# A change to a kernel

A Trainium2 kernel in raw Bass. Each change is traced through the code before it is run; then its result is given, and at the end why.

## The inputs

From the reference program:

~~~python
D_MODEL = 1024
BATCH = 1
SEQ = 512
DEPTH = 1
DEC_BATCH = 8
DEC_SEQ = 4
PAST_LEN = 2048
PAGE_SIZE = 128
D_MIX = D_MODEL
NSA_WIDTH = D_MIX // 2
GM_WIDTH = D_MIX - NSA_WIDTH
HEAD_DIM = 64
N_HEADS = NSA_WIDTH // HEAD_DIM
N_KV = 2
HPG = N_HEADS // N_KV
KV_WIDTH = N_KV * HEAD_DIM
L_BLK = 64
N_SEL = 16
WINDOW = 512
WIN_QBLK = 128
SEL_QBLK = 16
CMP_HIDDEN = 2 * HEAD_DIM
GM_DIM = 64
GM_GROUPS = GM_WIDTH // GM_DIM
CHUNK = 128
N_EGROUPS = 4
EXPERTS_PER_GROUP = 4
N_EXPERTS = N_EGROUPS * EXPERTS_PER_GROUP
TOP_K = 2
EXPERT_HIDDEN = 512
N_PROJ = NSA_WIDTH + 6 * KV_WIDTH + 3 * N_HEADS + 2 * GM_WIDTH
EPS = 1e-6
NEG_INF = -1e30
kernel_name = 'hymba_gmlp_nsa_hmoe_step'
~~~

The reference program's inputs, by name, type and shape:

~~~text
x_prompt: float32 [1, 512, 1024]
x_sample: float32 [8, 4, 1024]
cache_cmp_kv: float32 [1, 160, 128, 2, 2, 64]
cache_sel_kv: float32 [1, 160, 128, 2, 2, 64]
state_win_kv: float32 [1, 8, 512, 2, 2, 64]
page_table: int32 [8, 16]
norm1_g: float32 [1, 1024]
w_in: float32 [1, 1024, 2328]
pe_cmp: float32 [1, 2, 64, 64]
w_cmp1: float32 [1, 2, 4096, 128]
w_cmp2: float32 [1, 2, 128, 64]
gm_ln_g: float32 [1, 8, 64]
gm_ln_b: float32 [1, 8, 64]
w_spatial: float32 [1, 8, 128, 128]
b_spatial: float32 [1, 8, 128]
out_norm_g: float32 [1, 1024]
w_out: float32 [1, 1024, 1024]
norm2_g: float32 [1, 1024]
w_router_group: float32 [1, 1024, 4]
b_router_group: float32 [1, 4]
w_router_expert: float32 [1, 1024, 16]
b_router_expert: float32 [1, 16]
w_gate_e: float32 [1, 16, 1024, 512]
w_up_e: float32 [1, 16, 1024, 512]
w_down_e: float32 [1, 16, 512, 1024]
final_norm_g: float32 [1024]
~~~

## The kernel

This version passes the check below. Parts that the changes do not touch are left out, as marked.

~~~python
from contextlib import ExitStack
import numpy as np
import concourse.bass as bass
from concourse import mybir
F32 = mybir.dt.float32
I32 = mybir.dt.int32
U32 = mybir.dt.uint32
ALU = mybir.AluOpType
ACT = mybir.ActivationFunctionType
AX = mybir.AxisListType.X
P = 128
D = 1024
KD = D // P
SEQ = 512
NB, NT = 8, 4
NS = NB * NT
TOK = SEQ + NS
PT = SEQ // P
TILES = PT + 1
ROWS = [P] * PT + [NS]
# ... lines 21 to 28 left out
W = 512
GM = 8
# ... lines 31 to 60 left out
CURW = NS
# ... lines 62 to 75 left out
C_QF = C_WS + NS
# ... lines 77 to 85 left out
def constants():
# ... lines 87 to 96 left out
    for hf in range(2):
        token = (hf * HALF + b) * NT + t
        for r in range(P):
            c[token[r], C_SG + hf * P + r] = 1
            c[r, C_SO + (hf * H + head[r]) * NS + token[r]] = 1
# ... lines 102 to 113 left out
    q = np.arange(NS)
    c[:NS, C_WS:C_WS + NS] = (q[:, None] // NT == q // NT) & (q[:, None] <= q)
# ... lines 116 to 125 left out
    c[:, C_CU:C_CU + NS] = np.where(mine & (back >= 0), slope[:, None] * back, BIG)
# ... lines 127 to 134 left out
    earlier = (i[None, :] < i[:, None]).astype(np.float32).reshape(1, -1)
    return c, alibi, np.repeat(earlier, P, 0)
def hybrid_layer(nc, t, o):
    scratch_h2 = nc.dram_tensor("h2_rows", (TOK, D), F32, kind="Internal").ap()
    scratch_x3 = nc.dram_tensor("x3_rows", (TOK + CAP, D), F32, kind="Internal").ap()
    with ExitStack() as ctx:
# ... lines 141 to 143 left out
        def sem(name):
            if name not in sems:
                sems[name] = ctx.enter_context(nc.semaphore(name))
            return sems[name]
# ... lines 148 to 162 left out
        vcp = sb("vcp", [P, W])
# ... lines 164 to 187 left out
        ps = ctx.enter_context(nc.psum_tensor("ps", [P, 8, 512], F32))
        pb = [ps[:, i, :] for i in range(8)]
# ... lines 190 to 194 left out
        vn = vnr[:, :].rearrange("p (i n) -> p i n", i=TILES)
        ov = vn
# ... lines 197 to 208 left out
        wst = tabs[:, 1024:2048].rearrange("p (g n) -> p g n", g=GM)
        lsq = tabs[:, 2048:2560]
        wss = tabs[0:NS, 2560:2816].rearrange("p (g n) -> p g n", g=GM)
        bst = tabs[:, 2816:2824]
        bss = tabs[0:NS, 2824:2832]
# ... lines 214 to 276 left out
        caps = vcp[:, 0:E]
# ... lines 278 to 286 left out
        SUMMED = [[SPREAD.index((i, n)) + 1 for n in range(2)] for i in range(TILES)]
        SUM_BANK = (0, 2, 4, 6, 0)
        NORM_ORDER = (0, 1, 2, 4, 3)
        NORMED = [NORM_ORDER.index(i) for i in range(TILES)]
# ... lines 291 to 294 left out
        four_units = x2[:, PT, 768:768 + NS]
# ... lines 296 to 320 left out
        def expert_units(b, first, eng, last, ahead=None):
            def unit(e, half, par):
                return e, b * E + e, par, b * (E // 2) + half
            def turn(*u):
                if ahead is not None:
                    ahead(*unit(*u))
            turn(0, 0, 0)
            first(*unit(0, 0, 0))
            turn(1, 0, 1)
            first(*unit(1, 0, 1))
            turn(2, 1, 0)
            last(*unit(0, 0, 0))
            first(*unit(2, 1, 0))
            turn(3, 1, 1)
            last(*unit(1, 0, 1))
            with eng.Fori(1, E // 2 - 1) as m:
                first(*unit(2 * m + 1, m, 1))
                turn(2 * m + 2, m + 1, 0)
                last(*unit(2 * m, m, 0))
                first(*unit(2 * m + 2, m + 1, 0))
                turn(2 * m + 3, m + 1, 1)
                last(*unit(2 * m + 1, m, 1))
            last(*unit(E - 2, E // 2 - 1, 0))
            first(*unit(E - 1, E // 2 - 1, 1))
            last(*unit(E - 1, E // 2 - 1, 1))
        def rows_of(g):
            return slice(64 * g, 64 * g + 64)
        def page_numbers(eng, first):
            return [eng.value_load(pages[0:1, first + j:first + j + 1], min_val=0, max_val=NPOOL - 1) for j in range(PAGES)]
        def load_pages(eng, numbers, table, dst, name, part=slice(0, 256)):
            for j, page in enumerate(numbers):
                eng.dma_start(dst[:, 256 * j + part.start:256 * j + part.stop],
                              table[bass.ds(page, 1), :, part].rearrange("o p n -> (o p) n")).then_inc(sem(name), 16)
        KEYS, VALUES = slice(0, 128), slice(128, 256)
# ... lines 355 to 360 stand in the diff
        LAST = len(groups) - 1
        AFTER_SCORES = {5: [("turned", 0, 0)], 6: [("turned", 0, 2)], 19: [("turned", 1, 0)], 20: [("turned", 1, 2)]}
        AFTER_ALL = {0: [("selected", 0, 0)], 1: [("selected", 0, 1)], 2: [("selected", 0, 2)], 3: [("selected", 0, 3)],
                     5: [("turned", 0, 1)], 6: [("turned", 0, 3)], 7: [("values", 0, 0)],
# ... lines 365 to 370 stand in the diff
            return 2 * i + br_ if hs[-1] == HPG - 1 else None
        ORDER = (0, 1, 2, PT, 3)
        block = ctx.enter_context(nc.Block())
        @block.sync
        def _(sp):
            def load(dst, src, name):
                sp.dma_start(dst, src).then_inc(sem(name), 16)
            def w_in(nb):
                a, b = CUT[nb]
                dst = ring[:, WIN_SLOT[nb], WIN_AT[nb]:WIN_AT[nb] + KD * (b - a)].rearrange("p (k n) -> p k n", k=KD)
                load(dst, t["w_in"][:, a:b].rearrange("(k p) n -> p k n", p=P), "ring_in%d" % WIN_SLOT[nb])
            cmp_dst = ring[:, 2:4, :].rearrange("p s n -> p (s n)")
            load(vec[:, 0:KD], t["g1"], "g1_in")
            a, b = CUT[BLK_Q]
            wv = ring[:, WIN_SLOT[BLK_Q], 0:KD * (b - a)].rearrange("p (k n) -> p k n", k=KD)
            for h in range(0, KD, KD // 2):
                load(xr[:, h * TOK:(h + KD // 2) * TOK], t["xT"][:, h * TOK:(h + KD // 2) * TOK], "x_in%d" % (h > 0))
                load(wv[:, h:h + KD // 2, :], t["w_in"][h * P:(h + KD // 2) * P, a:b].rearrange("(k p) n -> p k n", p=P), "wv_in%d" % (h > 0))
            load(pages[:, :], t["pages"], "pages_in")
            load(cst[:, :], t["consts"], "cst_in")
            load(vec[:, KD:2 * KD], t["gout"], "pe_in")
            load(pe[:, :, :], t["pe"], "pe_in")
            load(w2[:, :, :], t["w2"], "pe_in")
            load(g2w, t["g2"].to_broadcast([32, D]), "pe_in")
            load(ring[:, 0:2, :], t["w1"], "pe_in")
            sp.wait_ge(sem("pages_in"), 16)
            load_pages(sp, page_numbers(sp, 0), t["cmp_pages"], cmp_dst, "cmp_in_sp")
# ... lines 398 to 401 left out
            load(tabs[0:NS, 2560:2816], t["ws_s"], "gm_in")
# ... lines 403 to 471 left out
            def up_in_turn(e, n):
# ... lines 473 to 479 left out
                after(sp, "u_mm", {2: 0, 3: 0, 4: 1}.get(n, n - 2))
# ... lines 481 to 497 left out
            sp.wait_ge(sem("mix_used"), ORDER.index(PT) + 1)
# ... lines 499 to 557 left out
            load(gf_quarters, t["gf"].rearrange("o (q n) -> q o n", q=4).to_broadcast([4, NS, 256]), "vectors_in")
# ... lines 559 to 567 left out
        def _(te):
            def mm(out, lhsT, rhs, start=True, stop=True):
                return nc.tensor.matmul(out, lhsT, rhs, start=start, stop=stop)
# ... lines 571 to 579 left out
            def compress(s, between=None):
# ... lines 581 to 593 left out
                for c in range(2):
                    for l in range(32):
                        if between is not None and c == 0 and l == 10:
# ... lines 597 to 613 left out
            def project(n):
                nb, i = divmod(n, TILES)
                a, b = CUT[nb]
                if i == 0 and nb != BLK_Q:
                    te.wait_ge(sem("ring_in%d" % WIN_SLOT[nb]), WIN_LOADS[nb])
                if n >= 4:
                    te.wait_ge(sem("proj_out"), n - 3)
                bank = bank_of(n)
                wv = ring[:, WIN_SLOT[nb], WIN_AT[nb]:WIN_AT[nb] + KD * (b - a)].rearrange("p (k n) -> p k n", k=KD)
                if i == PT:
                    cols = (b - a) // 4
                    for k in range(KD):
                        for j in range(4):
                            ins = mm(bank[NS * j:NS * j + NS, 0:cols], xT[:, k, SEQ:TOK],
                                     wv[:, k, cols * j:cols * j + cols], k == 0, k == KD - 1)
                    ins.then_inc(sem("proj_done"), 1)
                    return
                for k in range(KD):
                    if n == 0:
                        te.wait_ge(sem("xg_ready"), k + 1)
                        te.wait_ge(sem("wv_in%d" % (k >= KD // 2)), 16)
                    ins = mm(bank[:, 0:b - a], xT[:, k, i * P:i * P + P], wv[:, k, :], k == 0, k == KD - 1)
                ins.then_inc(sem("proj_done"), 1)
            def turned(n):
# ... lines 638 to 640 left out
                te.wait_ge(sem("proj_out"), n + 1)
# ... lines 642 to 653 left out
            def small_scores(hf):
                te.wait_ge(sem("qbd_ready"), 1)
                te.wait_ge(sem("comp_ready"), 2)
                te.wait_ge(sem("proj_out"), 4 * TILES)
# ... lines 658 to 727 left out
            def sampled(piece, hf, m):
                if piece == "small":
                    small_scores(hf)
                elif piece == "window":
                    window_scores(hf)
                elif piece == "importance":
                    importance(hf)
                elif piece == "window_turned":
                    window_turned(hf)
                elif piece == "selected":
                    selected_scores(hf, m)
                elif piece == "turned":
                    selected_turned(hf, m)
                else:
                    sampled_values(hf)
            def compressed_scores(c):
                if c == 0:
                    te.wait_ge(sem("pcomp_ready"), 3)
                else:
                    te.wait_ge(sem("pct_out"), 1)
                for k in range(2):
                    at = (2 * c + k) * P
                    out = pb[7][:, 64 * k:64 * k + 64].rearrange("p (g h n) -> p h g n", g=G, h=HPG)
                    for h in range(HPG):
                        ins = mm(out[:, h], qT[:, h, at:at + P], kcp[:, :])
                ins.then_inc(sem("pcs_mm"), 1)
            def compressed_turned(c):
                te.wait_ge(sem("pcp_ready"), c + 1)
# ... lines 756 to 762 stand in the diff
                ins.then_inc(sem("pcv_mm"), 1)
            def scores(s):
# ... lines 765 to 771 stand in the diff
                for h in hs:
                    for g in range(G):
                        at = (h - hs[0]) * n
                        ins = mm(pb[g][:, at:at + n], qT[rows_of(g), h, i * P:i * P + P], kt[rows_of(g), 0:n])
                ins.then_inc(sem("score_mm"), 1)
            def turn_probs(s):
                i, b, hs = groups[s]
# ... lines 779 to 785 stand in the diff
                for g in range(G):
                    for k in range(len(hs)):
                        for m in range(i + 1):
                            at = P * (m * len(hs) + k)
                            ins = nc.tensor.transpose(pb[4 + g][:, at:at + P],
                                                      prob[s % 3][:, g, n * k + P * m:n * k + P * m + P], ident)
                    ins.then_inc(sem("pt_mm"), 1)
            def values(s):
                i, b, hs = groups[s]
                for g in range(G):
                    te.wait_ge(sem("pt_out%d" % g), s + 1)
                pair = 2 * i + b
                if hs[0] == 0:
                    te.wait_ge(sem("pcv_ready"), 4)
                    if pair >= 1:
                        te.wait_ge(sem("oT_ready"), pair)
                n = P * len(hs)
                for m in range(i + 1):
                    for g in range(G):
                        col = 128 + 256 * b + 64 * g
                        ins = mm(pb[6][rows_of(g), P * hs[0]:P * hs[0] + n], kvn[:, m, col:col + 64],
                                 pts[s % 2][:, g, n * m:n * m + n], m == 0, m == i)
                ins.then_inc(sem("pv_mm"), 1)
            def turn_results(pair):
                te.wait_ge(sem("oT_ready"), pair + 1)
                if pair >= 1:
                    te.wait_ge(sem("combined"), pair)
# ... lines 813 to 815 left out
            project(0)
            project(1)
# ... lines 818 to 820 left out
            for j in range(4):
                ins = mm(pb[6][NS * j:NS * j + NS, PT:TILES], sq[0][:, SEQ:TOK], small[:, 0:1])
            ins.then_inc(sem("rs_mm"), 1)
            te.wait_ge(sem("cst_in"), 16)
            for n in range(2, TILES):
                project(n)
# ... lines 827 to 830 left out
            for n in range(TILES, 2 * TILES):
                project(n)
                if n == TILES + 1:
                    position_bias()
                if n > TILES:
                    turned(n - 1)
            compress(1, 2 * TILES - 1)
            for n in range(2 * TILES, 3 * TILES):
                project(n)
                if n > 2 * TILES:
                    turned(n - 1)
            compress(2, 3 * TILES - 1)
            for n in range(3 * TILES, 4 * TILES):
                project(n)
            compress(3)
            project(4 * TILES)
            compress_last()
            te.wait_ge(sem("turn_out"), 3 * TILES)
            te.wait_ge(sem("pcomp_ready"), 1)
            for g in range(G):
                mm(pb[4][64 * g:64 * g + 64, 0:PBLK], w2[:, 0, :], hp[:, 0, PBLK * g:PBLK * (g + 1)])
            for half in range(2):
                ins = mm(pb[4][64 * half:64 * half + 64, 64:128], hrep, w2[:, 1, :])
            ins.then_inc(sem("comp_mm"), 1)
            project(4 * TILES + 1)
            small_scores(0)
            compressed_scores(0)
            window_scores(0)
            project(4 * TILES + 2)
            compressed_turned(0)
# ... lines 861 to 876 stand in the diff
            compressed_values(0)
            def mix_turn(r):
                i = ORDER[r]
                rows = ROWS[i]
                te.wait_ge(sem("mix_ready"), r + 1)
                if r == 0:
                    te.wait_ge(sem("biased"), units_before[LAST + 1])
                else:
                    te.wait_ge(sem("mixT_ready"), 8 * r)
                for k in range(KD):
                    src = (ov, ug)[k // 4][0:rows, i, P * (k % 4):P * (k % 4) + P]
                    ins = nc.tensor.transpose(pb[k // 4][:, P * (k % 4):P * (k % 4) + rows], src,
                                              ident[0:rows, 0:rows])
                ins.then_inc(sem("mix_used"), 1)
            wo = ring[:, 4:6, :].rearrange("p s n -> p (s n)").rearrange("p (k n) -> p k n", k=KD)
            def out_product(r, n):
                i = ORDER[r]
                if n == 0:
                    te.wait_ge(sem("mixT_ready"), 8 * (r + 1))
                    te.wait_ge(sem("ring_in4"), WOUT_LOADS[0])
                    after(te, "x2_ready", 2 * r if i == PT else 2 * r - 3 if r and ORDER[r - 1] == PT else 2 * r - 1)
                else:
                    after(te, "x2_ready", 2 * r)
                if i == PT:
                    for k in range(KD):
                        for q in range(4):
                            ins = mm(pb[5][NS * q:NS * q + NS, 0:256], mixT[r % 2][:, k, 0:NS],
# ... lines 904 to 959 left out
            def router_parts(r):
                rows = ROWS[ORDER[r]]
                te.wait_ge(sem("x2T_ready"), 2 * (r + 1))
                if r == 0:
                    te.wait_ge(sem("combined"), 8)
# ... lines 965 to 1001 left out
            def second_rows_here(n):
                te.wait_ge(sem("in_slot"), TILES + 1)
                mm(pb[5 - n], second_here, h2[0][:, W * n:W * n + W], False, True).then_inc(sem("slot_mm"), 1)
            def tokens_in_slots(r, first=0):
                te.wait_ge(sem("in_slot"), first + r + (3 if first or r == PT else 1))
                rows = ROWS[ORDER[r]]
                last = r == PT and not first
                for k in range(2):
                    ins = mm(pb[1][0:CAP, E * last:E * last + E], in_slot[0:rows, r, k, 0:CAP], slot_of[0:rows, r, k, 0, :],
                             k == 0 and (r == 0 or last), k == 1 and (r == PT or r == PT - 1 and not first))
                if r == PT or r == PT - 1 and not first:
                    ins.then_inc(sem("slot_mm"), 1)
            def weights_in_slots():
                for r in range(TILES):
                    rows = ROWS[ORDER[r]]
                    for k in range(2):
                        ins = mm(pb[7][0:CAP, 128:128 + E], in_slot[0:rows, r, k, 0:CAP],
                                 slot_of[0:rows, r, k, 1, :], r == 0 and k == 0, r == PT and k == 1)
                ins.then_inc(sem("slot_mm"), 1)
            for v in range(LAST + 4):
                if 0 < v <= LAST:
                    scores(v)
                for piece in AFTER_SCORES.get(v, ()):
                    sampled(*piece)
                if 0 <= v - 2 <= LAST:
                    turn_probs(v - 2)
                if v == LAST + 1:
# ... lines 1029 to 1040 stand in the diff
            for hh in range(H):
                for hf in range(2):
                    at = C_SO + (hf * H + hh) * NS
                    ins = mm(pb[3][0:NS, 64 * hh:64 * hh + 64], cst[:, at:at + NS], osm[:, hf, :], hf == 0, hf == 1)
            ins.then_inc(sem("osamp_mm"), 1)
            mix_turn(1)
            out_product(0, 1)
            mix_turn(2)
            out_product(1, 0)
            rows_in_columns(0, 0)
            rows_in_columns(0, 1)
            out_product(1, 1)
            router_parts(0)
            mix_turn(3)
            router_sum(0)
            out_product(2, 0)
            rows_in_columns(1, 0)
            rows_in_columns(1, 1)
            positions(0)
            out_product(2, 1)
            router_parts(1)
            mix_turn(4)
            router_sum(1)
            out_product(3, 0)
            rows_in_columns(2, 0)
            rows_in_columns(2, 1)
            positions(1)
# ... lines 1068 to 1096 left out
            def gate_up(e, n, par, turn, light_done=None, cap=CAP, in_turn=False):
                te.wait_ge(sem("xt_ready"), 2 * n + 2)
                if light_done is None:
# ... lines 1100 to 1325 left out
            def last_expert_spread(i, n, has_own):
                j = SUMMED[i][n] - 1
                te.wait_ge(sem("last_rows"), 2)
                if i == PT and n == 1:
                    te.wait_ge(sem("x3_summed"), 5)
                    te.wait_ge(sem("x3_sq"), SQUARED.index(PT) + 1)
# ... lines 1332 to 1337 left out
                if i == PT:
                    te.wait_ge(sem("x3_summed"), SUMMED[0][0])
                    for q in range(4):
                        ins = mm(bank[NS * q:NS * q + NS, 0:256], rows_of_last[:, SEQ:TOK],
# ... lines 1342 to 1372 left out
        def _(act):
# ... lines 1374 to 1394 left out
            def samples_projected(nb, n, bank):
# ... lines 1396 to 1400 left out
                for j in range(4):
                    r = slice(NS * j, NS * j + NS)
                    if nb >= BLK_V:
                        ins = A((vn, ug)[nb - BLK_V][0:NS, PT, P * j:P * j + P], bank[r, 0:P], ACT.Gelu_apprx_tanh,
                                scale=rtok[r, PT:TILES])
                    elif nb == BLK_Q:
                        g, h = j // 2, 2 * (j % 2)
                        ins = A(stg[0:NS, n % 2, :].rearrange("p (h g d) -> p g h d", h=HPG, g=G)[:, g, h:h + 2],
                                bank[r, 0:P].rearrange("p (h d) -> p h d", h=2), ACT.Copy, scale=rsq[r, PT:TILES])
                    elif nb == BLK_KC:
                        dst = stk[0:NS, 0, P * j:P * j + P] if j < 2 else kvn[0:NS, PT, P * (j - 2):P * (j - 1)]
                        ins = A(dst, bank[r, 0:P], ACT.Copy, scale=rtok[r, PT:TILES])
                    else:
                        keys = min(70 * j + 70, 256) - 70 * j
                        ins = A(kvn[0:NS, PT, 256 + 70 * j:256 + 70 * j + keys], bank[r, 0:keys], ACT.Copy,
                                scale=rtok[r, PT:TILES])
                        if j == 3:
                            ins = A(gates[0:NS, PT, :], bank[r, keys:70], ACT.Copy, scale=rtok[r, PT:TILES])
                ins.then_inc(sem("proj_out"), 1)
            def projected(n):
# ... lines 1421 to 1426 left out
                elif nb >= BLK_V:
                    A((vn, ug)[nb - BLK_V][0:rows, i, :], bank[0:rows, :], ACT.Gelu_apprx_tanh, scale=rtok[0:rows, i:i + 1]).then_inc(sem("proj_out"), 1)
                elif nb == BLK_Q:
# ... lines 1430 to 1435 left out
                    ins.then_inc(sem("proj_out"), 1)
                elif nb == BLK_KC:
# ... lines 1438 to 1440 left out
                    A(kvn[0:rows, i, 0:256], bank[0:rows, 256:512], ACT.Copy, scale=rtok[0:rows, i:i + 1]).then_inc(sem("proj_out"), 1)
                else:
                    A(kvn[0:rows, i, 256:512], bank[0:rows, 0:256], ACT.Copy, scale=rtok[0:rows, i:i + 1])
                    A(gates[0:rows, i, :], bank[0:rows, 256:280], ACT.Copy, scale=rtok[0:rows, i:i + 1]).then_inc(sem("proj_out"), 1)
# ... lines 1445 to 1469 left out
            def sampled(piece, hf, m):
                if piece == "small":
                    compressed_weights(hf)
                elif piece == "window":
                    window_weights(hf)
                elif piece == "importance":
                    importance(hf)
                elif piece == "window_turned":
                    window_turned(hf)
                elif piece == "selected" and m == 3:
                    selected_weights(hf)
                elif piece == "turned":
# ... lines 1482 to 1489 left out
            def exponentials(s):
# ... lines 1491 to 1493 left out
                if hs[0] == 0 and pair >= 4:
                    act.wait_ge(sem("combined"), pair - 3)
# ... lines 1496 to 1526 left out
            act.wait_ge(sem("gate_ready"), 1)
            for n in range(2 * TILES, 3 * TILES):
                projected(n)
            act.wait_ge(sem("proj_out"), 3 * TILES)
            A(gates[:, :, :], gates[:, :, :], ACT.Exp, scale=-1.0).then_inc(sem("gate_exp"), 1)
            compress(2)
            for n in range(3 * TILES, 4 * TILES):
                projected(n)
            act.wait_ge(sem("recip"), 2)
            A(lst, lst, ACT.Sqrt).then_inc(sem("rstd"), 1)
            compress(3)
            for c in range(2):
                A(hp[:, c, :].rearrange("p (g i b) -> p i g b", g=G, i=PT),
                  pb[6 + c][:, 128:144].rearrange("p (i g b) -> p i g b", g=G, i=PT), ACT.Gelu_apprx_tanh,
                  bias=peb[:, c:c + 1]).then_inc(sem("hc_ready"), 1)
            projected(4 * TILES)
            act.wait_ge(sem("comp_mm"), 2)
            for n in range(2):
                ins = nc.scalar.copy(kvn[32 + 32 * n:64 + 32 * n, PT, :], pb[7][32 * n:32 * n + 32, :])
            ins.then_inc(sem("comp_ready"), 1)
            projected(4 * TILES + 1)
            compressed_weights(0)
            compressed_exp(0)
            window_weights(0)
            projected(4 * TILES + 2)
            importance(0)
            projected(4 * TILES + 3)
# ... lines 1554 to 1562 stand in the diff
            def mix_square(i, junk):
                act.wait_ge(sem("mix_sq"), TILES + ORDER.index(i))
                A(junk, ov[0:ROWS[i], i, :], ACT.Square, accum_out=rt[0:ROWS[i], 367 + i:368 + i]).then_inc(sem("mix_sq"), 1)
            def mix_root(part, count):
                act.wait_ge(sem("recip"), count)
                A(part, part, ACT.Sqrt).then_inc(sem("rstd"), 1)
            def mixed(r):
                rows = ROWS[ORDER[r]]
                act.wait_ge(sem("mix_used"), r + 1)
                if r >= 2:
                    act.wait_ge(sem("out_mm"), 2 * (r - 1))
                for k in range(KD):
                    A(mixT[r % 2][:, k, 0:rows], pb[k // 4][:, P * (k % 4):P * (k % 4) + rows],
                      ACT.Copy, scale=vec[:, KD + k:KD + k + 1]).then_inc(sem("mixT_ready"), 1)
            def square_of(r, n):
                i = ORDER[r]
                act.wait_ge(sem("x2_ready"), 2 * r + n + 1)
                after(act, "x2_sq", 2 * r + n)
                A(work[0:ROWS[i], 2560:3072], x2[0:ROWS[i], i, W * n:W * n + W], ACT.Square,
                  accum_out=small[0:ROWS[i], 16 + 2 * i + n:17 + 2 * i + n]).then_inc(sem("x2_sq"), 1)
            def root_of(r):
                i = ORDER[r]
                act.wait_ge(sem("recip"), 5 + r)
                A(small[:, 48 + i:49 + i], small[:, 48 + i:49 + i], ACT.Sqrt).then_inc(sem("rstd"), 1)
            def normed(r):
                i = ORDER[r]
                rows = ROWS[i]
                act.wait_ge(sem("rstd"), 5 + r)
                after(act, "h2_out%d" % (r % 2), 16 * (r // 2))
                A(h2[r % 2][0:rows, :], x2[0:rows, i, :], ACT.Copy, scale=small[0:rows, 48 + i:49 + i]
                  ).then_inc(sem("h2_ready"), 1)
            def rows_cleared():
                act.wait_ge(sem("mix_used"), TILES)
                for n in range(2):
                    A(xe[n].rearrange("p (c n) -> p c n", c=KD), ident[:, None, :].to_broadcast([P, KD, P]), ACT.Copy, scale=0.0).then_inc(sem("osamp_out"), 1)
            def columns_out(r):
                rows = ROWS[ORDER[r]]
                act.wait_ge(sem("x2_turned"), 2 * r + 1)
                after(act, "logit_mm", 2 * r - 1)
                nc.scalar.copy(h2T[:, 0:4, 0:rows],
                               pb[2][:, :].rearrange("p (k n) -> p k n", k=4)[:, :, 0:rows]).then_inc(sem("x2T_ready"), 1)
            for v in range(LAST + 4):
                if v == 1:
                    compressed_out(1)
                for piece in AFTER_SCORES.get(v, ()):
                    sampled(*piece)
                if v <= LAST:
                    exponentials(v)
                if 0 <= v - 2 <= LAST:
# ... lines 1612 to 1629 stand in the diff
            mix_square(PT, work[0:NS, 2560:3072])
            mixed(1)
            act.wait_ge(sem("combined"), 8)
            mix_square(3, work[:, 2560:3072])
            mix_root(norms[:, :, 3:5], 4)
            act.wait_ge(sem("mix_sq"), 2 * TILES)
            square_of(0, 0)
            square_of(0, 1)
            root_of(0)
            act.wait_ge(sem("attn_done"), 1)
            for r in range(1, PT):
                mixed(r + 1)
                columns_out(r - 1)
                normed(r - 1)
                square_of(r, 0)
                square_of(r, 1)
                root_of(r)
            columns_out(3)
            normed(3)
            rows_cleared()
            square_of(4, 0)
            columns_out(4)
            act.wait_ge(sem("slot_mm"), 1)
            A(early_found, pb[1][0:CAP, 0:2], ACT.Copy, bias=EMPTY).then_inc(sem("osamp_out"), 1)
            square_of(4, 1)
            root_of(4)
# ... lines 1656 to 1725 left out
            def squares_and_roots():
# ... lines 1727 to 1743 left out
                def root(i):
                    act.wait_ge(sem("x3_sq"), SQUARED.index(i) + 1)
# ... lines 1746 to 1760 left out
                for q in range(4):
                    act.dma_start(o[1][:, 256 * q:256 * q + 256], pt_quarters[NS * q:NS * q + NS, :]).then_inc(sem("stored"), 16)
# ... lines 1763 to 1771 left out
        def _(dve):
# ... lines 1773 to 1848 left out
            V.tensor_tensor(wst, wst, cst[:, C_TRI:C_TRI + P][:, None, :].to_broadcast([P, GM, P]), ALU.mult
                            ).then_inc(sem("gm_ready"), 1)
            V.tensor_tensor(wss, wss, cst[0:NS, C_WS:C_WS + NS][:, None, :].to_broadcast([NS, GM, NS]), ALU.mult
                            ).then_inc(sem("gm_ready"), 1)
            link(V.memset(lst, 1.0))
            for i in range(TILES):
                rows = ROWS[i]
                dve.wait_ge(sem("proj_out"), BLK_V * TILES + i + 1)
                v = vn[0:rows, i, :].rearrange("p (g d) -> p g d", g=GM)
                mean, var = small[0:rows, 136:144], lst[0:rows, 8 * i:8 * i + 8]
                link(V.tensor_reduce(mean, v, AX, ALU.add))
                link(V.tensor_scalar(mean, mean, 1.0 / HD, None, ALU.mult))
                link(V.tensor_tensor(v, v, mean[:, :, None].to_broadcast([rows, GM, HD]), ALU.subtract))
                s2 = lsq[0:rows, :].rearrange("p (g d) -> p g d", g=GM)
                link(V.tensor_tensor(s2, v, v, ALU.mult))
                link(V.tensor_reduce(var, s2, AX, ALU.add))
            link(V.tensor_scalar(lst, lst, 1.0 / HD, EPS, ALU.mult, ALU.add))
            V.reciprocal(lst, lst).then_inc(sem("recip"), 1)
            dve.wait_ge(sem("rstd"), 2)
            for i in range(TILES):
                rows = ROWS[i]
                v = vn[0:rows, i, :].rearrange("p (g d) -> p g d", g=GM)
                r = lst[0:rows, 8 * i:8 * i + 8]
                link(V.tensor_tensor(v, v, r[:, :, None].to_broadcast([rows, GM, HD]), ALU.mult))
                link(V.tensor_tensor(vn[0:rows, i, :], vn[0:rows, i, :], lng[0:rows, :], ALU.mult))
                link(V.tensor_tensor(vn[0:rows, i, :], vn[0:rows, i, :], lnb[0:rows, :], ALU.add))
# ... lines 1875 to 1887 stand in the diff
                                                 op0=ALU.add, op1=ALU.mult)
                link(ins)
                dve.wait_ge(sem("kv_out"), 32 * TILES + 16)
                dve.sem_inc(sem("gm_done"), 1)
            mc, ms, mw = (small[:, 128 + k:129 + k] for k in range(3))
            lc, ls, lw = (small[:, 131 + k:132 + k] for k in range(3))
            m2 = small[:, 134:135]
            gr = small[:, 136:139]
            lows = small[:, 140:145]
            pc = small[:, 96:128]
            cur = small[:, 0:32]
            imp = small[:, 56:88]
            def ttr(out, a, b, acc, scale=1.0):
                return V.tensor_tensor_reduce(out, a, b, scale, 3.0e38, ALU.add, ALU.min, acc)
            def small_scores(hf):
                if hf == 0:
                    dve.wait_ge(sem("kvc_first"), 16)
                    dve.wait_ge(sem("kvc_out"), 16 * (TILES - 1))
                link(V.memset(cur, BIG))
                link(V.tensor_copy(cur[:, 16 * hf:16 * hf + 16], cst[:, C_CU:C_CU + 16]))
                dve.wait_ge(sem("samp_small"), hf + 1)
                out = pb[SMALL]
                ttr(pc, out[:, 0:32], cst[:, C_SB:C_SB + BLKS], mc).then_inc(sem("cmp_biased"), 1)
                link(ttr(pwin[:, WIN:WINW], out[:, 32:64], cur, m2))
                link(ttr(psel[:, PAST:SELW], out[:, 64:96], cur, lows[:, 4:5]))
                t24 = small[:, 32:56]
                link(V.tensor_tensor(t24, out[:, 96:120], cst[:, C_HM:C_HM + 24], ALU.mult))
# ... lines 1915 to 1962 left out
            def sampled(piece, hf, m):
                if piece == "small":
                    small_scores(hf)
                elif piece == "window":
                    window_scores(hf)
                elif piece == "importance":
                    importance(hf)
                elif piece == "selected":
                    selected_scores(hf, m)
                elif piece == "values":
# ... lines 1973 to 2018 left out
            def combine(pair):
                i, b = divmod(pair, 2)
                dve.wait_ge(sem("probs"), H * (pair + 1))
                if pair == 0:
                    dve.wait_ge(sem("pcv_ready"), 4)
                at = 376 + 8 * (pair % 4)
                ri = rt[:, 152:160]
                link(V.reciprocal(ri, rt[:, at:at + 8]))
                link(V.tensor_tensor(ri, ri, gates[:, i, 8 + 8 * b:16 + 8 * b], ALU.mult))
                dve.wait_ge(sem("o_turned"), pair + 1)
                scaled = pair_scaled
                link(V.tensor_tensor(scaled.rearrange("p (g h d) -> p g h d", g=G, h=HPG),
                                     pb[7][:, :].rearrange("p (h g d) -> p g h d", g=G, h=HPG),
                                     ri.rearrange("p (g h) -> p g h", g=G)[:, :, :, None].to_broadcast([P, G, HPG, HD]),
                                     ALU.mult))
                V.tensor_tensor(ov[:, i, :], ov[:, i, :], scaled, ALU.add).then_inc(sem("combined"), 1)
                dve.wait_ge(sem("combined"), pair + 1)
            dve.wait_ge(sem("hc_ready"), 10)
            V.tensor_copy(hrep.rearrange("p (g h n) -> p g h n", g=G, h=HPG),
                          hp[:, 1, :].rearrange("p (g n) -> p g n", g=G)[:, :, None, :].to_broadcast([P, G, HPG, PBLK])
                          ).then_inc(sem("pcomp_ready"), 1)
            dve.wait_ge(sem("comp_mm"), 2)
            V.tensor_copy(kcs[:, :], pb[6][:, 0:256]).then_inc(sem("comp_ready"), 1)
            dve.wait_ge(sem("comp_mm"), 3)
            link(V.memset(kcp[:, :], 0.0))
            for g in range(G):
                ins = V.tensor_copy(kcp[rows_of(g), PBLK * g:PBLK * g + PBLK], pb[4][rows_of(g), 0:PBLK])
            ins.then_inc(sem("pcomp_ready"), 1)
            link(V.tensor_copy(small[:, 96:160], pb[4][:, 64:128]))
            V.tensor_tensor(vcp[:, :].rearrange("p (h d) -> p h d", h=H),
                            small[:, 96:160][:, None, :].to_broadcast([P, H, HD]),
                            cst[:, C_VM:C_VM + H][:, :, None].to_broadcast([P, H, HD]), ALU.mult
                            ).then_inc(sem("pcomp_ready"), 1)
            dve.wait_ge(sem("pcomp_ready"), 3)
            small_scores(0)
            compressed_biased(0)
            window_scores(0)
            compressed_probs(0)
# ... lines 2057 to 2067 stand in the diff
            def mix_scaled(i):
                rows = ROWS[i]
                for m in range(2):
                    v = (ov, ug)[m][0:rows, i, :]
                    ins = V.tensor_scalar(v, v, norms[0:rows, 1 - m, i:i + 1], None, ALU.mult)
                    if m == 0:
                        link(ins)
                ins.then_inc(sem("mix_ready"), 1)
# ... lines 2076 to 2084 stand in the diff
                    mix_mean(norms[:, :, 0:3])
                if v == LAST:
# ... lines 2087 to 2093 stand in the diff
            dve.wait_ge(sem("mix_sq"), 2 * TILES)
            mix_mean(norms[:, :, 3:5])
            dve.wait_ge(sem("rstd"), 4)
            mix_scaled(PT)
            mix_scaled(3)
            token = rt[:, 500:500 + TILES]
            logits, gmax, turned8 = rt[:, 0:120], rt[:, 120:128], rt[:, 136:144]
            two8, best8 = rt[:, 128:136], rt[:, 180:188]
            mask4, le, turned16 = rt[:, 144:148], rt[:, 148:164], rt[:, 164:180]
            oh = rt[:, 188:268].rearrange("p (i e) -> p i e", e=E)
            run = rt[:, 268:284]
            ge, ex2 = rt[:, 284:304].rearrange("p (i e) -> p i e", e=4), rt[:, 304:309]
            w1c = rt[:, 309:314]
            wk = rt[:, 314:324].rearrange("p (i k) -> p i k", k=2)
            prod = rt[:, 324:356].rearrange("p (k e) -> p k e", k=2)
            pos = rt[:, 440:450].rearrange("p (i k) -> p i k", k=2)
            gsum = rt[:, 450:455]
            second16 = rt[:, 456:472]
            def routing_prepared():
                dve.wait_ge(sem("vectors_in"), 32)
                link(V.memset(work[:, 2240:2520], 0.0))
                V.tensor_reduce(quarter_sum, ident.rearrange("p (q c) -> p c q", q=4)[:, 0:24, :], AX, ALU.add)
                link(V.memset(brg[:, 4:8], -BIG))
                for a, b, n in ((0, 0, 4), (4, 8, E)):
                    V.tensor_tensor(wrg[:, :, b:b + n], wr[:, :, a:a + n],
                                    vec[:, 2 * KD:3 * KD][:, :, None].to_broadcast([P, KD, n]), ALU.mult)
                    ins = V.tensor_copy(brg[:, b:b + n], br[:, a:a + n])
# ... lines 2121 to 2128 left out
            def residual(r, n):
# ... lines 2130 to 2135 left out
                if i == PT:
                    for q in (2 * n, 2 * n + 1):
                        v = x2[0:NS, PT, 256 * q:256 * q + 256]
                        ins = V.tensor_tensor(v, pb[5][NS * q:NS * q + NS, 0:256], v, ALU.add)
# ... lines 2140 to 2450 left out
            def sums_and_norms():
# ... lines 2452 to 2455 left out
                link(V.tensor_copy(same_row.rearrange("p (q m) -> p q m", q=4), four_units[:, None, :].to_broadcast([P, 4, NS])))
# ... lines 2457 to 2494 left out
        def _(po):
# ... lines 2496 to 2510 left out
            for i in range(TILES):
                po.wait_ge(sem("proj_out"), BLK_KC * TILES + i + 1)
# ... lines 2513 to 2515 left out
            for i in range(TILES):
# ... lines 2517 to 2519 left out
                po.wait_ge(sem("proj_out"), BLK_KW * TILES + i + 1)
# ... lines 2521 to 2526 left out
            po.dma_start(o[8], vn[0:NS, PT, :]).then_inc(sem("kv_out"), 16)
# ... lines 2528 to 2619 left out
def _layouts(inp):
    def a(name):
        return np.asarray(inp[name])
    x = np.concatenate([a("x_prompt")[0], a("x_sample").reshape(NS, D)], 0)
    consts, alibi, earlier = constants()
# ... lines 2625 to 2629 left out
    return {
# ... lines 2631 to 2642 left out
        "ws_t": ws.transpose(2, 0, 1).reshape(P, GM * P),
        "ws_s": np.tile(ws[:, :NT, :NT].transpose(2, 0, 1), (NB, 1, NB)).reshape(NS, GM * NS),
# ... lines 2645 to 2654 left out
_OUTS = [(SEQ, D), (NS, D)] + [(SEQ, 256), (NS, 256)] * 3 + [(NS, 512)]
_SHAPES = [(1, SEQ, D), (NB, NT, D)] + [(1, 1, SEQ, 2, G, HD), (1, NB, NT, 2, G, HD)] * 3 + [(1, NB, NT, GM, HD)]
# ... lines 2657 to 2671 left out
~~~

## The check

Each version is built for the chip and then run in the instruction-level simulator with its race detector on. The run must end, and the outputs must be finite and agree with the reference within bounds. A version can fail by a data race, a semaphore race, a deadlock, NaN or inf, wrong values, a read of memory that it has not written, or a refusal by the build. The simulator fills memory that was never written with NaN and refuses most reads of bytes that still belong to an earlier tile.

## Change 1, to the kernel above

~~~diff
--- before.py
+++ after.py
@@ -355,6 +355,7 @@
         def bank_of(n):
             return pb[(0, 1, 4, 5)[n % 4] if n // TILES == BLK_U else n % 4]
         SMALL, STREAM = 3, 2
+        GATED = (2, 3, 4, 5, 6, 7, 0, 1)
         heads_at_once = (4, 2, 1, 1)
         groups = [(i, br_, range(h, h + heads_at_once[i])) for i in range(PT) for br_ in range(2)
                   for h in range(0, HPG, heads_at_once[i])]
@@ -365,6 +366,7 @@
                      8: [("small", 1, 0), ("window", 1, 0)], 10: [("importance", 1, 0)], 11: [("window_turned", 1, 0)],
                      14: [("selected", 1, 0)], 15: [("selected", 1, 1)], 16: [("selected", 1, 2)], 17: [("selected", 1, 3)],
                      19: [("turned", 1, 1)], 20: [("turned", 1, 3)], 21: [("values", 1, 0)]}
+        WEIGHED = {**AFTER_ALL, 8: [], 9: AFTER_ALL[8]}
         units_before = [sum(G * len(hs) for _, _, hs in groups[:s]) for s in range(len(groups) + 1)]
         def pair_ended(s):
             i, br_, hs = groups[s]
@@ -756,7 +758,7 @@
                 nc.tensor.transpose(pb[7][:, 128:256], xc, ident).then_inc(sem("pct_mm"), 1)
             def compressed_values(c):
                 te.wait_ge(sem("pct_out"), 2)
-                te.wait_ge(sem("gm_done"), 3)
+                te.wait_ge(sem("gm_done"), 1)
                 after(te, "pcv_ready", 2 * c)
                 for k in range(2):
                     ins = mm(pb[7 - k][:, :], pcT[c][rows_of(k), :], vcp[rows_of(k), :])
@@ -765,7 +767,7 @@
                 i, b, hs = groups[s]
                 n = P * (i + 1)
                 if s == 0:
-                    te.wait_ge(sem("gm_done"), 1)
+                    te.wait_ge(sem("gm_done"), 2)
                 else:
                     te.wait_ge(sem("biased"), units_before[s])
                 kt = (ksT, kwT)[b]
@@ -779,7 +781,7 @@
                 n = P * (i + 1)
                 te.wait_ge(sem("probs"), units_before[s + 1])
                 if s == 0:
-                    te.wait_ge(sem("gm_done"), 2)
+                    te.wait_ge(sem("gm_done"), 3)
                 else:
                     te.wait_ge(sem("pt_out0"), s)
                     te.wait_ge(sem("pt_out1"), s)
@@ -861,16 +863,17 @@
             importance(0)
             project(4 * TILES + 3)
             compressed_scores(1)
-            project(4 * TILES + 4)
-            te.wait_ge(sem("proj_out"), 5 * TILES)
             te.wait_ge(sem("gm_ready"), 3)
             te.wait_ge(sem("comp_ready"), 2)
             for g in range(GM):
+                ins = mm(pb[6][0:NS, 64 * g:64 * g + 64], wss[:, g, :], vn[0:NS, PT, 64 * g:64 * g + 64])
+            ins.then_inc(sem("gm_mm"), 1)
+            project(4 * TILES + 4)
+            for g in GATED:
+                if g % 2 == 0:
+                    te.wait_ge(sem("proj_out"), 4 * TILES + (5, 2, 3, 4)[g // 2])
                 mm(pb[(0, 1, 4, 5)[g // 2]][:, 256 * (g % 2):256 * (g % 2) + 256], wst[:, g, :], vn[:, 0:PT, 64 * g:64 * g + 64]
                    ).then_inc(sem("gm_mm"), 1)
-            for g in range(GM):
-                ins = mm(pb[6][0:NS, 64 * g:64 * g + 64], wss[:, g, :], vn[0:NS, PT, 64 * g:64 * g + 64])
-            ins.then_inc(sem("gm_mm"), 1)
             compressed_turned(1)
             window_turned(0)
             scores(0)
@@ -1029,12 +1032,12 @@
                     mix_turn(0)
                 if 0 <= v - 3 <= LAST:
                     values(v - 3)
-                if v == 0:
-                    compressed_values(1)
                 if v >= 4 and pair_ended(v - 4) is not None:
                     turn_results(pair_ended(v - 4))
                 for piece in AFTER_ALL.get(v, ()):
                     sampled(*piece)
+                if v == 0:
+                    compressed_values(1)
             out_product(0, 0)
             turn_results(7)
             te.wait_ge(sem("samp_o"), 2)
@@ -1554,9 +1557,10 @@
             projected(4 * TILES + 4)
             compressed_exp(1)
             window_turned(0)
-            act.wait_ge(sem("gm_done"), 3)
             compressed_out(0)
             def gated_square(i):
+                if i == 0:
+                    act.wait_ge(sem("gm_done"), 3)
                 after(act, "mix_sq", i)
                 A(vcp[0:ROWS[i], :], ug[0:ROWS[i], i, :], ACT.Square,
                   accum_out=rt[0:ROWS[i], 362 + i:363 + i]).then_inc(sem("mix_sq"), 1)
@@ -1612,18 +1616,18 @@
                     probs_out(v - 2)
                 if 2 <= v < 2 + TILES:
                     gated_square(v - 2)
-                if v == LAST - 2:
-                    act.wait_ge(sem("combined"), 6)
-                    for i in range(3):
-                        mix_square(i, vcp[:, :])
                 if v == LAST - 1:
                     mix_root(norms[:, :, 0:3], 3)
                 if v == LAST + 1:
                     mixed(0)
                 if v >= 3 and pair_ended(v - 3) is not None:
                     results_out(pair_ended(v - 3), v - 3)
-                for piece in AFTER_ALL.get(v, ()):
+                for piece in WEIGHED.get(v, ()):
                     sampled(*piece)
+                if v == LAST - 2:
+                    act.wait_ge(sem("combined"), 6)
+                    for i in range(3):
+                        mix_square(i, vcp[:, :])
             act.wait_ge(sem("osamp_mm"), 1)
             nc.scalar.copy(ov[0:NS, PT, :], pb[3][0:NS, :]).then_inc(sem("osamp_out"), 1)
             act.wait_ge(sem("osamp_out"), 1)
@@ -1875,13 +1879,15 @@
             dve.sem_inc(sem("gm_ready"), 1)
             def gating(groups_now):
                 for g in groups_now:
-                    dve.wait_ge(sem("gm_mm"), 2 * (g // 2) + 2)
+                    dve.wait_ge(sem("gm_mm"), 2 + GATED.index(g))
+                    dve.wait_ge(sem("proj_out"), 5 * TILES)
                     u = ug[:, 0:PT, 64 * g:64 * g + 64]
                     src = pb[(0, 1, 4, 5)[g // 2]][:, 256 * (g % 2):256 * (g % 2) + 256].rearrange("p (c d) -> p c d", c=PT)
                     ins = V.scalar_tensor_tensor(out=u, in0=src, scalar=bst[:, g:g + 1], in1=u, op0=ALU.add, op1=ALU.mult)
                 ins.then_inc(sem("gm_done"), 1)
             def gating_samples():
-                dve.wait_ge(sem("gm_mm"), GM + 1)
+                dve.wait_ge(sem("gm_mm"), 1)
+                dve.wait_ge(sem("proj_out"), 5 * TILES)
                 for g in range(GM):
                     u = ug[0:NS, PT, 64 * g:64 * g + 64]
                     ins = V.scalar_tensor_tensor(out=u, in0=pb[6][0:NS, 64 * g:64 * g + 64], scalar=bss[:, g:g + 1], in1=u,
@@ -2057,11 +2063,10 @@
             compressed_out(0)
             importance(0)
             compressed_biased(1)
+            gating_samples()
             compressed_probs(1)
-            gating(range(0, 4))
-            gating(range(4, GM))
+            gating((2, 3, 0, 1))
             compressed_out(1)
-            gating_samples()
             def mix_mean(part):
                 link(V.tensor_scalar(part, part, 1.0 / W, EPS, ALU.mult, ALU.add))
                 V.reciprocal(part, part).then_inc(sem("recip"), 1)
@@ -2076,9 +2081,13 @@
             for v in range(LAST + 6):
                 if v <= LAST:
                     bias(v)
+                if v == 0:
+                    gating((4, 5, 6, 7))
+                if v == 5:
+                    combine(0)
                 if 0 <= v - 2 <= LAST:
                     probs_out(v - 2)
-                if v >= 5 and pair_ended(v - 5) is not None:
+                if v > 5 and pair_ended(v - 5) is not None:
                     combine(pair_ended(v - 5))
                 if v == LAST - 1:
                     dve.wait_ge(sem("mix_sq"), TILES + 3)
@@ -2087,7 +2096,7 @@
                     dve.wait_ge(sem("rstd"), 3)
                     for i in range(3):
                         mix_scaled(i)
-                for piece in AFTER_ALL.get(v, ()):
+                for piece in WEIGHED.get(v, ()):
                     sampled(*piece)
             link(V.memset(small[:, 0:64], 1.0))
             dve.sem_inc(sem("attn_done"), 1)
~~~

### Trace

**Step 1. Hunks in order.**
- h1: `GATED = (2, 3, 4, 5, 6, 7, 0, 1)` is a new order of gating groups.
- h2: `WEIGHED` is `AFTER_ALL` with entry 8 moved to 9.
- h3: `compressed_values` waits `gm_done` 1 instead of 3 (banks 6, 7).
- h4: `scores(0)` waits `gm_done` 2 instead of 1 (banks 0, 1).
- h5: `turn_probs(0)` waits `gm_done` 3 instead of 2 (banks 4, 5).
- h6: the sample gating matmuls (bank 6) move before `project(24)`. The prompt gating matmuls follow `GATED`, with a `proj_out` wait per pair. `gm_mm` is renumbered.
- h7: `compressed_values(1)` moves after the `AFTER_ALL` pieces of v=0.
- h8: the ScalarE wait on `gm_done` 3 moves from before `compressed_out(0)` into `gated_square(0)`.
- h9: ScalarE `mix_square` moves to the end of v=19; the pieces use `WEIGHED`.
- h10: `gating` waits `2 + GATED.index(g)` and `proj_out` 25; `gating_samples` waits `gm_mm` 1.
- h11: VectorE runs `gating_samples`, `compressed_probs(1)`, `gating((2,3,0,1))`, `compressed_out(1)`.
- h12: `gating((4,5,6,7))` moves to v=0; `combine(0)` moves before `probs_out(3)`.
- h13: VectorE pieces use `WEIGHED`.

**Step 2. Numbers on `gm_mm` and the banks.** Eight sample matmuls raise it once, to 1. Then g=2,3,4,5,6,7,0,1 raise it to 2,3,4,5,6,7,8,9. `bank_of` for n=20..24 gives banks 0,1,4,5,0. Group pair (2,3) goes to bank 1, used by n=21, and waits `proj_out` 22. Pair (4,5), bank 4, n=22, waits 23. Pair (6,7), bank 5, n=23, waits 24. Pair (0,1), bank 0, n=24, waits 25. Each wait matches the evacuation of the bank's last projection.

**Step 3. Bank 6 written earlier: is an old reader still there?** VectorE's `kcs` copy reads `pb[6][:, 0:256]`, and ScalarE's GELU reads bank 6 before its copy raises `comp_ready`. The retained `te.wait_ge(sem("comp_ready"), 2)` covers both. Most of the small, window and importance code is left out. For the second half those pieces run in the main loop among `values` and `turn_results`, and `SMALL, STREAM = 3, 2` names their banks, so bank 6 is not indicated. `wss` and `vn` are covered by `gm_ready` 3.

**Step 4. Does waiting for `gm_ready` before `project(24)` make a cycle?** Its third increment follows the `vn` normalisation, which needs `rstd` 2. ScalarE gives that after projections up to n=19. VectorE then waits for `proj_out` 25 in `gating_samples`, before `compressed_probs(1)`. ScalarE reaches `projected(24)` before `compressed_exp(1)`, and importance(0) and `compressed_biased(1)` precede the wait on VectorE. No printed cycle. The `kv_out` wait depends on GpSimd code that is partly left out; its printed waits are on projections.

**Step 5. `gm_done` values.** The samples give 1 (after `link` and the `kv_out` wait), groups (2,3,0,1) give 2, groups (4..7) give 3. `compressed_values` needs bank 6 free: 1 suffices. `scores(0)` needs banks 0 and 1: 2 suffices. `turn_probs(0)` needs banks 4 and 5: 3 suffices. At v=0 VectorE's `bias(0)` needs `scores(0)`, which needs only 2, so gating (4..7) is reached.

**Step 6. h8: `ov` is `vn`; can ScalarE overwrite it before the gating matmuls read it?** The body of `compressed_out` is left out, but it presumably follows `pcv_mm`. `compressed_values(0)` stands after every gating matmul on TensorE, and the Trainium skill's TensorE page says matmuls complete in program order. The `vn` store is covered by `kv_out` inside `gm_done` 1. `gated_square` overwrites `vcp` from v=2, after `compressed_out(1)` at v=1 consumed the second product. That closes likewise on `pcv_mm`.

**Step 7. h10: the per-group wait.** The old line was `2 * (g // 2) + 2`: with the old order, groups 0 and 1 both waited for 2, so VectorE read a bank only after both of its matmuls. The new line for g=2 waits `gm_mm` 2: the samples plus g=2 only. The matmul of g=3 writes `pb[1][:, 256:512]` and raises `gm_mm` to 3. VectorE's read for g=2 is `pb[1][:, 0:256]`, same bank, all four quadrants. Does another wait order g=3 before that read? `proj_out` 25 comes from `project(24)`, which precedes both gating matmuls. `compressed_probs(1)` rests on ScalarE's `compressed_exp(1)`, which rests on VectorE and projections; no printed line there implies g=3. The order g=3 → TensorE `compressed_turned(1)` → `compressed_out(1)` comes after this gating on VectorE. Nothing orders them.

The same holds for g=0, which waits for 8 while g=1 (9) writes `pb[0][:, 256:512]`.

The Trainium skill's PSUM page says a TensorE write and a VectorE read on one bank and quadrant collide even at disjoint columns, and that the guard must be by bank × quadrant, not by address. The kernel itself guards that way elsewhere: `compressed_scores(1)` waits `pct_out` 1, although it writes only columns 0:128 of bank 7, away from the transposes at 128:256.

**Step 8. The other groups.** Groups 4..7 run after `compressed_out(1)`, which must follow `pct_mm` from a transpose behind all eight gating matmuls. Those pairs are ordered. The samples are read after the one increment on the last of eight, so bank 6 is ordered too.

**Step 9. h7, h9, h12, h13.** `selected(0,0)` before `compressed_values(1)`: ScalarE acts on selected only at m=3, and `compressed_out(1)` is met at v=1, so no cycle appears. `WEIGHED`: TensorE writes banks 3 and 2 at v=8, VectorE reads at v=9 after `bias(9)`, and importance follows at v=10. Key 9 was empty. The window body is left out; if it were streamed in pieces it could block, but nothing printed says so. `combine(0)` at v=5 needs `turn_results(0)` at TensorE v=4, which needs ScalarE v=3. The guard `v > 5` drops only pair 0. `mix_square` at v=19 needs `combined` 6 (group 13, VectorE v=18), and VectorE's `mix_sq` 8 is asked at v=20. Fine.

**Step 10. Weighing.** Slots, counts and deadlock checks hold on the printed lines. The fault is the lost pair wait: bank 1 (read g=2, write g=3) is met first, then bank 0. In likely timing VectorE is late, since it waits for `proj_out` 25 and `compressed_probs(1)`, so a detector that looks only at real overlap, or only at bytes, may stay silent, and values would be right. A detector that asks for an order per bank reports it. The forecast is a PSUM bank conflict, with a real chance of a pass.

Verdict before the run: it fails with a data race (chance of passing: 40 in 100).

### Result

The version failed with a data race.

~~~text
PsumBankConflict: PSUM bank conflict (core 0): DVE READ(ps) and the earlier PE WRITE(ps) both use PSUM bank 1, partitions 0-31, and nothing orders them: the earlier instruction is PE instruction #702 and engine DVE is only synchronized with PE instructions through #701.
Prior Instruction I-3363 :  PE Matmult out=[dt.float32@ps_set+768:[[4096, 128], [1, 256]]] in=[dt.float32@vnr_set+192:[[2560, 128], [512, 4], [1, 64]], dt.float32@tabs_set+1408:[[4096, 128], [1, 128]]] start_tensor_calc=True stop_tensor_calc=True tile_size=(128, 128) tile_position=(0, 0)  update:S[gm_mm]++1
Current Instruction I-9074 : DVE TensorScalarPtr wait:S[proj_out]>=25 out=[dt.float32@ugr_set+128:[[2560, 128], [512, 4], [1, 64]]] in=[dt.float32@ps_set+512:[[4096, 128], [1, 256]], dt.float32@tabs_set+2818:[[4096, 128], [1, 1]], dt.float32@ugr_set+128:[[2560, 128], [512, 4], [1, 64]]] op0=AluOpType.add reverse0=False op1=AluOpType.mult reverse1=False apply_transpose=False is_tensor_scalar_addr=False is_scalar_tensor_tensor=True is_tensor_tensor_scan=False negate_second_output=False 
~~~

## Trying a fix

Step 7 found it. VectorE's `proj_out` 25 instruction reads `ps` from column 512 for g=2. TensorE's #702 writes column 768 for g=3 in bank 1, and VectorE is synchronized only through #701. Each group must wait for its pair's odd member, which also mends g=0 against g=1 in bank 0.

~~~diff
--- before.py
+++ after.py
@@ -1880,5 +1880,5 @@
             def gating(groups_now):
                 for g in groups_now:
-                    dve.wait_ge(sem("gm_mm"), 2 + GATED.index(g))
+                    dve.wait_ge(sem("gm_mm"), 2 + GATED.index(g | 1))
                     dve.wait_ge(sem("proj_out"), 5 * TILES)
                     u = ug[:, 0:PT, 64 * g:64 * g + 64]
~~~

The waits become 3, 3, 9, 9 and later 5, 5, 7, 7, so both writers of a bank are finished before its first read. TensorE reaches 9 with no wait beyond `proj_out` 25, which VectorE already asks for, so no new cycle arises. The remaining risk is a second fault in left-out bodies: the window pieces VectorE and ScalarE now take at v=9, or the earlier `compressed_out(0)`. A pass is more likely than not. Chance of passing: 78 in 100.

The patched version passed the check.

The pass confirms that waiting for the odd group of each pair orders the matmuls ahead of the reads of their bank, and that no second fault appears in this run; the patched version was not run on a chip. The patch cures the fault. It gives up only the overlap of VectorE's even-group read with its partner's matmul, and mends g=0 as well as g=2. The new `proj_out` waits, the moves and `WEIGHED` stay, though none was tested alone.

## Why change 1 failed

The deciding rule, from the Trainium skill's PSUM page, is to guard by bank and quadrant, not by columns. Before the change `2 * (g // 2) + 2` made both groups of a pair wait for both matmuls of their bank. The page says such an overlap raises `PSUM_COLLISION` and mostly returns wrong data. A chip is therefore exposed whenever the two accesses coincide; how often they would was not measured.

The trace in hindsight. The forecast was right. Step 7 decided it, and step 10's "bank 1 (read g=2, write g=3) is met first" holds.

Some closings rested on left-out bodies: steps 3 and 9 on the small, window and importance code, step 4 on GpSimd code, step 6 on "presumably follows `pcv_mm`", step 8 on `compressed_out(1)`, which "must follow `pct_mm`". VectorE had passed the `kv_out` wait in `gating_samples` before it reached bank 1, so the failing run bears step 4 out. The patched version, the same but for the `gm_mm` wait, met no fault in the code that steps 3, 6 and 9 rest on. It does not test step 8, whose order the new wait also gives.

The failing run also settles step 10's doubt: the checker demands an order between these two accesses to one bank and the same partitions, although their columns are disjoint.

To carry over. When matmuls that share a PSUM bank are reordered and their semaphore renumbered, check that each read by another engine is ordered against every matmul that writes the same bank and quadrant, not merely after the one whose columns it reads. A matmul may come before the read or wait until after it, and the order may also follow from other waits.
